# A change to a kernel

A Trainium2 kernel in Tile. Each change is traced through the code before it is run; then its result is given, and at the end why.

## The inputs

From the reference program:

~~~python
D_MODEL = 1024
BATCH = 1
SEQ = 512
DEPTH = 1
CHUNK = 64
EPS = 1e-6
HG_HEADS = 4
HG_DK = 128
HG_DV = 128
HG_WIDTH = HG_HEADS * HG_DK
HG_VWIDTH = HG_HEADS * HG_DV
DN_HEADS = 4
DN_DK = 128
DN_DV = 128
DN_KW = DN_HEADS * DN_DK
DN_VW = DN_HEADS * DN_DV
CONV_W = 4
D_FF = -(-8 * D_MODEL // (3 * 256)) * 256
IN_SIZES = (HG_WIDTH, HG_WIDTH, HG_VWIDTH, HG_VWIDTH,
            DN_KW, DN_KW, DN_VW,
            DN_VW, DN_HEADS, DN_HEADS,
            D_MODEL, D_MODEL)
IN_WIDTH = sum(IN_SIZES)
IN_SPLITS = tuple(int(s) for s in np.cumsum(IN_SIZES)[:-1])
kernel_name = "hgrn2_gdn_parallel_hybrid"
_drawn_inputs = setup_inputs
def setup_inputs(seed: int = 0) -> dict:
    key = jax.random.key(seed)
    ks = jax.random.split(key, 20)
    f32 = jnp.float32
    def nrm(k, shape, scale):
        return jax.random.normal(k, shape, f32) * scale
    def gain(k, n):
        return 1.0 + 0.02 * jax.random.normal(k, (DEPTH, n), f32)
    dt = jnp.exp(jax.random.uniform(ks[6], (DEPTH, DN_HEADS), f32, np.log(1e-3), np.log(1e-1)))
    return {
        "x": jax.random.normal(ks[0], (BATCH, SEQ, D_MODEL), f32),
        "hg_lower_bounds": nrm(ks[1], (DEPTH, HG_WIDTH), 0.1),
        "pre_mix_w": gain(ks[2], D_MODEL),
        "w_in": nrm(ks[3], (DEPTH, D_MODEL, IN_WIDTH), D_MODEL ** -0.5),
        "hg_norm_w": gain(ks[4], HG_DV),
        "conv_w": nrm(ks[5], (DEPTH, CONV_W, 2 * DN_KW + DN_VW), CONV_W ** -0.5),
        "dn_a_log": jnp.log(jax.random.uniform(ks[7], (DEPTH, DN_HEADS), f32, 1.0, 16.0)),
        "dn_dt_bias": dt + jnp.log(-jnp.expm1(-dt)),
        "dn_norm_w": gain(ks[8], DN_DV),
        "w_o_hg": nrm(ks[9], (DEPTH, HG_VWIDTH, D_MODEL), HG_VWIDTH ** -0.5),
        "w_o_dn": nrm(ks[10], (DEPTH, DN_VW, D_MODEL), DN_VW ** -0.5),
        "w_out": nrm(ks[11], (DEPTH, D_MODEL, D_MODEL), D_MODEL ** -0.5),
        "post_mix_w": gain(ks[12], D_MODEL),
        "pre_ffn_w": gain(ks[13], D_MODEL),
        "w_gate_up": nrm(ks[14], (DEPTH, D_MODEL, 2 * D_FF), D_MODEL ** -0.5),
        "w_down": nrm(ks[15], (DEPTH, D_FF, D_MODEL), D_FF ** -0.5),
        "post_ffn_w": gain(ks[16], D_MODEL),
    }
def setup_inputs(seed=0):
    import zlib
    import numpy as np
    out = dict(_drawn_inputs(seed))
    spreads = {}
    factors = {'hg_norm_w': 4.676,
     'dn_norm_w': 4.992,
     'post_mix_w': 3.503,
     'pre_ffn_w': 3.299,
     'post_ffn_w': 4.946}
    for name, (base, spread) in spreads.items():
        noise = np.random.default_rng([zlib.crc32(name.encode()), seed]).standard_normal(out[name].shape)
        drawn = base * np.exp(spread * noise) if base else spread * noise
        out[name] = __import__('jax').numpy.asarray(drawn.astype(out[name].dtype))
    for name, factor in factors.items():
        out[name] = (out[name] * factor).astype(out[name].dtype)
    return out
~~~

## The kernel

This version passes the check below. Parts that the changes do not touch are left out, as marked.

~~~python
import math
from contextlib import ExitStack, nullcontext
import numpy as np
import concourse.bass as bass
import concourse.tile as tile
from concourse import mybir
F32 = mybir.dt.float32
F32R = mybir.dt.float32r
BF16 = mybir.dt.bfloat16
U32 = mybir.dt.uint32
AF = mybir.ActivationFunctionType
ALU = mybir.AluOpType
P = 128
S = 512
D = 1024
KD = D // P
NC_ = S // P
NH = 4
DFF = 2816
NF = DFF // P
EPS = 1e-6
NEG = -30000.0
HG_LEVELS = (64, 32, 16, 8, 4, 2, 1)
HG_MASKS = (16, 8, 4, 2, 1)
OFF = dict(hg_q=0, hg_f=512, hg_i=1024, hg_g=1536, dn_q=2048, dn_k=2560, dn_v=3072,
           dn_g=3584, dn_ab=4096, m_a=4104, m_b=5128)
ORDER = ["dn_k", "dn_q", "hg_f", "dn_v", "hg_q", "dn_g", "hg_g", "m_b0", "m_b1", "m_a0", "m_a1"]
def _cols(name):
    if name in ("m_a0", "m_b0"):
        return OFF[name[:3]]
    if name in ("m_a1", "m_b1"):
        return OFF[name[:3]] + 512
    return OFF[name]
class K:
    def __init__(self, ctx, nc, tc, I, out):
        self.nc, self.tc, self.I, self.out = nc, tc, I, out
        e = ctx.enter_context
        self.cp = e(tc.tile_pool(name="cp", bufs=1))
        self.wp = e(tc.tile_pool(name="wp", bufs=1))
        self.bp = e(tc.tile_pool(name="bp", bufs=1))
        self.tp = e(tc.tile_pool(name="tp", bufs=1))
        self.dp = e(tc.tile_pool(name="dp", bufs=1, space=bass.MemoryType.DRAM))
        self.ps = e(tc.tile_pool(name="ps", bufs=1, space=bass.MemoryType.PSUM))
        self.n = self.ncol = self.nraw = 0
        self.log = {}
    def name(self, s):
        self.n += 1
        return f"{s}_{self.n}"
    def slot(self, i, shape, dt=F32):
        return self.bp.tile(shape, dt, tag=f"s{i}", name=self.name(f"s{i}"), bufs=1)
    def dct(self, shape=(P, NH, P), dt=F32):
        return self.tp.tile(list(shape), dt, tag="dct", name=self.name("dct"), bufs=9)
    def hct(self, shape=(P, NH, P), dt=F32):
        return self.tp.tile(list(shape), dt, tag="hct", name=self.name("hct"), bufs=7)
    def st(self):
        return self.tp.tile([P, NH, P], F32, tag="st", name=self.name("st"), bufs=3)
    def sm(self, shape, bufs=1):
        nm = self.name("sm")
        return self.cp.tile(shape, F32, tag=nm, name=nm, bufs=1)
    def col(self):
        if self.ncol % 16 == 0:
            self.cols = self.sm([P, 16])
        self.ncol += 1
        return self.cols[:, (self.ncol - 1) % 16:(self.ncol - 1) % 16 + 1]
    def bank(self, tag, bufs, shape):
        return self.ps.tile(list(shape), F32, tag=tag, name=self.name(tag), bufs=bufs)
    def mm_ps(self, shape=(P, 512)):
        return self.bank("mm", 3, shape)
    def dps(self, shape=(P, NH, P)):
        return self.bank("dps", 3, shape)
    def hps(self, shape=(P, NH, P)):
        return self.bank("hps", 2, shape)
    def wload(self, src, shape):
        nc = self.nc
        n = shape[1] * shape[2]
        with self.tc.high_priority():
            raw = self.wp.tile([P, 1040], F32, tag="raw", name=self.name("raw"), bufs=2)
            hi = self.wp.tile([P, 1040], F32R, tag="whi", name=self.name("whi"), bufs=3)
            lo = self.wp.tile([P, 1040], F32R, tag="wlo", name=self.name("wlo"), bufs=3)
            nc.sync.dma_start(out=raw[:, :n], in_=src)
            nc.scalar.copy(hi[:, :n], raw[:, :n])
            nc.vector.tensor_tensor(out=lo[:, :n], in0=raw[:, :n], in1=hi[:, :n].bitcast(F32),
                                    op=ALU.subtract)
        r = lambda t: t[:, :n].rearrange("p (a b) -> p a b", a=shape[1])
        return r(hi), r(lo)
    def mm3(self, ps, lh, ll, rh, rl, start, stop):
        mm = self.nc.tensor.matmul
        return [mm(ps, lh, rh, start=start, stop=False), mm(ps, lh, rl, start=False, stop=False),
                mm(ps, ll, rh, start=False, stop=stop)]
    def split(self, hi, lo, src, eng=None):
        self.nc.scalar.copy(hi, src)
        self.tt(lo, src, hi.bitcast(F32), ALU.subtract, eng)
    def dense_in(self, name, evac, x=None, fts=range(4)):
        xh, xl = x or (self.xhi, self.xlo)
        for ft in fts:
            wh, wl = self.wload(self.I["w_in_a"][ORDER.index(name) * 4 + ft], (P, KD, P))
            ps = self.mm_ps()
            for k in range(KD):
                for m in self.mm3(ps, wh[:, k, :], wl[:, k, :], xh[k // 4][:, k % 4, :], xl[k // 4][:, k % 4, :],
                                  k == 0, k == KD - 1):
                    self.log.setdefault(name, []).append(m)
            with self.tc.high_priority():
                evac(ft, ps)
        return m
    def sigmoid(self, out, in_, tmp=None):
        a = self.nc.scalar.activation
        t = tmp if tmp is not None else out
        a(t, in_, AF.Exp, scale=-1.0)
        a(t, t, AF.Ln, bias=self.one)
        a(out, t, AF.Exp, scale=-1.0)
    def tt(self, out, a, b, op, eng=None):
        (eng or self.nc.vector).tensor_tensor(out=out, in0=a, in1=b, op=op)
    def stt(self, out, a, s, b, op0, op1):
        self.nc.vector.scalar_tensor_tensor(out=out, in0=a, scalar=s, in1=b, op0=op0, op1=op1)
    def consts(self):
        nc, I = self.nc, self.I
        nc.scalar.preload_act_table_set("natural_log_exp_and_others")
        self.onesr = self.cp.tile([P, P], F32R, name="onesr")
        self.first = nc.vector.memset(self.onesr.bitcast(F32), 1.0)
        self.one = self.cp.tile([P, 1], F32, name="one")
        nc.vector.memset(self.one, 1.0)
        self.eps = self.cp.tile([P, 1], F32, name="eps")
        nc.vector.memset(self.eps, EPS)
        self.lnqs = self.cp.tile([P, 1], F32, name="lnqs")
        nc.vector.memset(self.lnqs, -0.5 * math.log(128.0))
        self.pmw = self.cp.tile([P, KD], F32, name="pmw")
        nc.gpsimd.dma_start(out=self.pmw, in_=I["pre_mix_w"])
        ncm = 3 + len(HG_MASKS)
        self.cm = self.cp.tile([P, ncm, P], F32, name="cm")
        self.ident, self.triu, self.negm = (self.cm[:, i, :] for i in range(3))
        self.hgm = {h: self.cm[:, 3 + i, :] for i, h in enumerate(HG_MASKS)}
        self.cw = self.cp.tile([P, 12, 4], F32, name="cw")
        self.hnw = self.cp.tile([P, 1], F32, name="hnw")
        self.dnw = self.cp.tile([P, 1], F32, name="dnw")
        self.albc = self.cp.tile([P, 2, 4], F32, name="albc")
        self.lbraw = self.cp.tile([P, 4], F32, name="lbraw")
    def load_consts(self):
        nc, I = self.nc, self.I
        nc.sync.dma_start(out=self.cm[:, 1:], in_=I["cmat"][:, 1:])
        nc.gpsimd.dma_start(out=self.cw, in_=I["conv_w"])
        nc.gpsimd.dma_start(out=self.hnw, in_=I["hg_norm_w"])
        nc.gpsimd.dma_start(out=self.dnw, in_=I["dn_norm_w"])
        nc.gpsimd.dma_start(out=self.lbraw, in_=I["hg_lower_bounds"])
        nc.gpsimd.dma_start(out=self.albc[:, 0, :], in_=I["dn_a_log"].partition_broadcast(P))
        nc.gpsimd.dma_start(out=self.albc[:, 1, :], in_=I["dn_dt_bias"].partition_broadcast(P))
    def start(self):
        nc, I = self.nc, self.I
        V, A = nc.vector, nc.scalar
# ... lines 149 to 156 left out
        for k in range(KD):
# ... lines 158 to 160 left out
            if k % 2 == 0:
                raw, hi, lo = (self.wp.tile([P, 1040], F32 if t == "raw" else F32R, tag=t, name=self.name(t), bufs=n)
# ... lines 163 to 182 left out
        A.activation(self.rstd, self.ssq, AF.Ln, scale=1.0 / D, bias=self.eps)
        A.activation(self.rstd, self.rstd, AF.Exp, scale=-0.5)
# ... lines 185 to 213 left out
    def normalise(self):
        self.xhi = [self.slot(i, [P, 4, S], F32R) for i in range(2)]
        self.xlo = [self.slot(2 + i, [P, 4, S], F32R) for i in range(2)]
        for k in range(KD):
            g, j = k // 4, k % 4
            x, h, pw = self.xr[g][:, j, :], self.xhi[g][:, j, :], self.pmw[:, k:k + 1]
            self.tt(x, x, self.rbc, ALU.mult, self.nc.gpsimd)
            self.nc.scalar.activation(h, x, AF.Copy, scale=pw)
            self.stt(self.xlo[g][:, j, :], x, pw, h.bitcast(F32), ALU.mult, ALU.subtract)
    def small_hg(self):
        nc = self.nc
        V, A = nc.vector, nc.scalar
# ... lines 226 to 242 left out
        A.activation(self.ln1m, lb, AF.Ln, scale=-1.0, bias=self.one)
        self.tt(self.dAB, self.ln1m, self.lnlb, ALU.subtract)
    def gates(self):
        nc = self.nc
        V, A = nc.vector, nc.scalar
# ... lines 248 to 254 left out
        A.activation(e, e, AF.Ln, bias=self.one)
# ... lines 256 to 264 left out
        A.activation(ea, ea, AF.Ln, bias=self.one)
# ... lines 266 to 270 left out
        self.tt(self.Gm, self.Gm, lnb.rearrange("p c h -> p (c h)"), ALU.subtract)
        gp = self.dps((16, P))
        nc.tensor.matmul(gp, g, self.triu, start=True, stop=True)
        gs = self.sm([16, P])
        A.copy(gs, gp)
        gd = self.dp.tile([16 * P], F32, name="gd")
        nc.gpsimd.dma_start(out=gd.rearrange("(a b) -> a b", a=16), in_=gs)
        self.gb = self.slot(8, [P, NC_, NH, P])
        self.gdma = nc.gpsimd.dma_start(out=self.gb.rearrange("p c h t -> p (c h t)"), in_=gd.partition_broadcast(P))
    def gates_late(self):
        V, A = self.nc.vector, self.nc.scalar
        self.gl = self.sm([P, NC_, 4])
        V.tensor_copy(self.gl, self.gb[:, :, :, P - 1])
        self.egl = self.sm([P, NC_, 4])
        A.activation(self.egl, self.gl, AF.Exp)
        self.kdw = self.sm([P, NC_, 4])
        self.tt(self.kdw, self.gl, self.Gm.rearrange("p (c h) -> p c h", c=NC_), ALU.subtract)
        A.activation(self.kdw, self.kdw, AF.Exp)
    def conv_evac(self, y, base, scale=None):
        def f(h, ps):
            if scale is not None:
                t = self.dct((P, 512))
                self.tt(t, ps, scale, ALU.mult)
                ps = t
            w = lambda j: self.cw[:, base + h, j:j + 1]
            self.nc.scalar.activation(y[:, h, :], ps, AF.Copy, scale=w(3))
            for s in (1, 2, 3):
                self.stt(y[:, h, s:], ps[:, :S - s], w(3 - s), y[:, h, s:], ALU.mult, ALU.add)
        return f
    def silu(self, y):
        for h in range(0, NH, 2):
            t = self.dct((P, 512)), self.dct((P, 512))
            for i in range(2):
                self.sigmoid(t[i], y[:, h + i, :])
                self.tt(y[:, h + i, :], y[:, h + i, :], t[i], ALU.mult)
    def colsum(self, sq, ct, ps, n=512, after=None):
        hi, lo = ct((P, n), F32R), ct((P, n), F32R)
        self.split(hi, lo, sq)
        ps = ps((P, n))
        with self.tc.issue_after(after.ins) if after else nullcontext():
            self.nc.tensor.matmul(ps, self.onesr, hi, start=True, stop=False)
            self.nc.tensor.matmul(ps, self.onesr, lo, start=False, stop=True)
        return ps
    def l2(self, y, qscale, after):
        nc = self.nc
        A = nc.scalar
        for h in range(NH):
            t = self.dct((P, 512))
            A.activation(t, y[:, h, :], AF.Square)
            ps = self.colsum(t, self.dct, self.dps, after=after[h])
            A.activation(t, ps, AF.Ln, bias=self.eps)
            if qscale:
                A.activation(t, t, AF.Exp, scale=-0.5, bias=self.lnqs)
            else:
                A.activation(t, t, AF.Exp, scale=-0.5)
            self.tt(y[:, h, :], y[:, h, :], t, ALU.mult)
    def dn_scratch(self):
        nc = self.nc
        z = self.dct((P, P))
        with self.tc.issue_after(self.gdma.ins):
            nc.gpsimd.memset(z, 0.0)
        t3 = [self.dp.tile([NC_ * NH, P + 1, P], F32, name=f"scr{i}") for i in range(3)]
        self.full = [t[:, :P, :].rearrange("h j i -> j h i") for t in t3]
        self.blk = lambda i, d, m, n, s=1: bass.AP(t3[i].tensor, t3[i].offset + d,
                                                   [[32 * P + 32, 4 * NC_ * NH], [s * P, m], [1, n]])
        nc.gpsimd.dma_start(out=self.full[2], in_=z.unsqueeze(1).to_broadcast([P, NC_ * NH, P]))
    def dn_decay(self, c):
        lm = self.dct()
        gmb = self.Gm[:, c * 4:c * 4 + 4].unsqueeze(2).to_broadcast([P, NH, P])
        self.tt(lm, self.gb[:, c], gmb, ALU.subtract)
        self.stt(lm, lm, 0.0, self.negm.unsqueeze(1).to_broadcast([P, NH, P]), ALU.min, ALU.add)
        self.nc.scalar.activation(lm, lm, AF.Exp)
        return lm
    def dn_early(self):
        nc = self.nc
        self.B = self.slot(9, [P, NC_, NH, P])
        self.U = self.slot(10, [P, NC_, NH, P])
        w = self.slot(15, [P, 2048])
        Bb = w[:, :1024].rearrange("p (i j) -> p i j", i=32)
        for c in range(NC_):
            self.dn_kk(c)
            if c % 2:
                hs = slice(c * NH - NH, c * NH + NH)
                nc.gpsimd.dma_start(out=self.full[0][:, hs], in_=self.B[:, c - 1:c + 1].rearrange("p c h t -> p (c h) t"))
        for i in range(2):
            nc.gpsimd.dma_start(out=Bb[i * 64:i * 64 + 64], in_=self.blk(0, 0, 32, 32))
        with self.tc.high_priority():
            self.dn_sub(Bb, w[:, 1024:1536].rearrange("p (i j) -> p i j", i=32), w[:, 1536:])
    def dn_kk(self, c):
        nc = self.nc
        cs = slice(c * P, c * P + P)
        lm = self.dn_decay(c)
        ps = self.dps()
        for h in range(NH):
            nc.tensor.matmul(ps[:, h, :], self.kT[:, h, cs], self.kT[:, h, cs], start=True, stop=True)
        self.tt(self.B[:, c], ps, lm, ALU.mult)
    def dn_sub(self, Bb, R, tmp):
        nc = self.nc
        V = nc.vector
        with self.tc.issue_after(self.first.ins):
            V.memset(R, 0.0)
        for i in range(2):
# ... lines 373 to 385 left out
    def dn_inv(self, between):
        nc = self.nc
        A, T = nc.scalar, nc.tensor
        CS = range(NC_)
        B, U = ([x[:, c] for c in CS] for x in (self.B, self.U))
        T0 = self.slot(14, [P, NC_, NH, P])
        Tm = [T0[:, c] for c in CS]
        between = iter(between)
        now = self.tc.high_priority
        def products(*lst):
            with now(), self.tc.issue_after(next(between).ins):
                for o, l, r in lst:
                    T.matmul(o, l, r, start=True, stop=True)
        halves = [(slice(i, i + 32), slice(i + 32, i + 64)) for i in (0, 64)]
        for L, _ in halves:
            nc.gpsimd.dma_start(out=T0[L, :, :, L].rearrange("p c h t -> p (c h) t"), in_=self.full[1][L, :, L])
        for c in (0, 2):
            hs = slice(c * NH, c * NH + 2 * NH)
            nc.gpsimd.dma_start(out=self.U[:, c:c + 2].rearrange("p c h t -> p (c h) t"), in_=self.full[2][:, hs])
        P1 = []
        for c in CS:
            ps = self.dps()
            P1.append(self.dct())
            for L, H in halves:
                products(*((ps[H, h, :32], B[c][L, h, H], Tm[c][L, h, L]) for h in range(NH)))
                with now():
                    A.copy(P1[c][H, :, :32].rearrange("p h (q e) -> p h e q", e=2),
                           ps[H, :, :32].rearrange("p h (e q) -> p h e q", e=2))
        for c in CS:
            ps = self.dps()
            for L, H in halves:
                products(*((ps[L, h, :32], P1[c][H, h, :32], U[c][H, h, H]) for h in range(NH)))
                with now():
                    A.mul(U[c][L, :, H], ps[L, :, :32], -1.0)
        for c in CS:
            ps = self.dps()
            with now(), self.tc.issue_after(next(between).ins):
                for h in range(NH):
                    T.transpose(ps[:64, h, :64], U[c][:64, h, :64], self.ident[:64, :64])
            Tm[c] = self.dct()
            with now():
                A.copy(Tm[c][:64, :, :64], ps[:64, :, :64])
        H = slice(64, P)
        L = slice(0, 64)
        P1 = []
        for c in CS:
            ps = self.dps()
            products(*((ps[H, h, L], B[c][L, h, H], Tm[c][L, h, L]) for h in range(NH)))
            P1.append(self.dct())
            with now():
                A.copy(P1[c][H, :, L], ps[H, :, L])
        for c in CS:
            ps = self.dps()
            products(*((ps[L, h, L], P1[c][H, h, L], U[c][H, h, H]) for h in range(NH)))
            with now():
                A.mul(U[c][L, :, H], ps[L, :, L], -1.0)
    def dn_prep(self, c):
        nc = self.nc
        A, T = nc.scalar, nc.tensor
        cs = slice(c * P, c * P + P)
        lm = self.dn_decay(c)
        ps = self.dps()
        for h in range(NH):
            T.matmul(ps[:, h, :], self.kT[:, h, cs], self.qT[:, h, cs], start=True, stop=True)
        self.tt(self.B[:, c], ps, lm, ALU.mult)
        ps = self.dps()
        for h in range(NH):
            T.transpose(ps[:, h, :], self.kT[:, h, cs], self.ident)
        eg = self.gb[:, c]
        A.activation(eg, eg, AF.Exp)
        self.stt(self.kT[:, :, cs], self.kT[:, :, cs], -1.0, eg, ALU.mult, ALU.mult)
        self.tt(self.qT[:, :, cs], self.qT[:, :, cs], eg, ALU.mult)
        self.tt(self.gb[:, c], ps, self.kdw[:, c, :].unsqueeze(2).to_broadcast([P, NH, P]), ALU.mult)
    def dn_step(self, c):
        nc = self.nc
        V, A, T = nc.vector, nc.scalar, nc.tensor
        cs = slice(c * P, c * P + P)
        ps = self.dps()
# ... lines 464 to 468 left out
        Y = self.dct()
        A.copy(Y, ps)
        ps = self.dps()
# ... lines 472 to 481 left out
        if c < NC_ - 1:
# ... lines 483 to 486 left out
            if c:
                for h in range(NH):
                    self.stt(Sn[:, h, :], self.Sd[:, h, :], self.egl[:, c, h:h + 1], ps[:, h, :],
                             ALU.mult, ALU.add)
            else:
                V.tensor_copy(Sn, ps)
            self.Sd = Sn
        return self.head_norm(c, o, self.gdn, self.odn, self.dct, self.dps)
    def head_norm(self, c, o, gate, dst, ct, ps):
        nc = self.nc
        A = nc.scalar
        cs = slice(c * P, c * P + P)
        r = ct((P, 512))
        A.activation(r, o.rearrange("p h t -> p (h t)"), AF.Square)
        og = ct()
        self.tt(og, o, gate[:, :, cs], ALU.mult)
        yield
        sp = self.colsum(r, ct, ps)
        A.activation(r, sp, AF.Ln, scale=1.0 / P, bias=self.eps)
        A.activation(r, r, AF.Exp, scale=-0.5)
        self.tt(og, og, r.rearrange("p (h t) -> p h t", h=NH), ALU.mult)
        hi, lo = dst
        self.split(hi[:, :, cs], lo[:, :, cs], og)
    def hg_prep(self):
        nc = self.nc
        V, A = nc.vector, nc.scalar
        f = self.hf
        self.hk = self.slot(13, [P, NC_, NH, P])
        for c in range(NC_):
            fc, kc = f[:, c], self.hk[:, c]
            e = self.hct()
            A.activation(e, fc, AF.Abs)
            A.activation(e, e, AF.Exp, scale=-1.0)
            A.activation(e, e, AF.Ln, bias=self.one)
            self.stt(kc, fc, 0.0, e, ALU.max, ALU.add)
            self.stt(fc, fc, 0.0, e, ALU.min, ALU.subtract)
            z = self.hct()
            for h in range(NH):
                A.activation(kc[:, h, :], kc[:, h, :], AF.Exp, scale=-1.0, bias=self.ln1m[:, h:h + 1])
                A.activation(z[:, h, :], fc[:, h, :], AF.Abs, bias=self.dAB[:, h:h + 1])
                V.tensor_scalar(out=fc[:, h, :], in0=fc[:, h, :], scalar1=self.ln1m[:, h:h + 1],
                                scalar2=self.lnlb[:, h:h + 1], op0=ALU.add, op1=ALU.max)
            A.activation(z, z, AF.Exp, scale=-1.0)
            A.activation(z, z, AF.Ln, bias=self.one)
            self.tt(z, z, fc, ALU.add)
            for h in range(NH):
                V.tensor_tensor_scan(out=fc[:, h, :], data0=self.onesr.bitcast(F32), data1=z[:, h, :], initial=0.0,
                                     op0=ALU.mult, op1=ALU.add)
    def hg_attn(self, c, out):
        nc = self.nc
        V, A, T = nc.vector, nc.scalar, nc.tensor
        b, k, q = self.hf[:, c], self.hk[:, c], self.hq[:, c]
        AT = self.hct()
        out.append(AT)
        pr = self.hct()
        self.tt(pr, k, q, ALU.mult, nc.gpsimd)
        ps = self.colsum(pr.rearrange("p h t -> p (h t)"), self.hct, self.hps)
        self.tt(AT, ps.rearrange("p (h t) -> p h t", h=NH), self.ident.unsqueeze(1).to_broadcast([P, NH, P]), ALU.mult)
        v = lambda x: x.rearrange("p h (n two) -> p h n two", two=2)
        bv, qv, kv, av = v(b), v(q), v(k), v(AT)
        E = self.hct((P, NH, 64))
        self.tt(E, bv[:, :, :, 1], bv[:, :, :, 0], ALU.subtract, nc.gpsimd)
        A.activation(E, E, AF.Exp)
        self.tt(E, E, qv[:, :, :, 1], ALU.mult)
        self.tt(E, E, kv[:, :, :, 0], ALU.mult)
        ps = self.colsum(E.rearrange("p h n -> p (h n)"), self.hct, self.hps, 256)
        V.copy_predicated(av[:, :, :, 1], self.hgm[1].rearrange("p (n two) -> p n two", two=2)[:, :, 1].bitcast(U32)
                          .unsqueeze(1).to_broadcast([P, NH, 64]), ps.rearrange("p (h n) -> p h n", h=NH))
        yield
        for lev in HG_LEVELS[:-1]:
            v = lambda x: x.rearrange("p h (n two t) -> p (h n) two t", two=2, t=lev)
            n = NH * P // (2 * lev)
            E = self.hct()
            Ev, bv, qv, kv = v(E), v(b), v(q), v(k)
            ref = bv[:, :, 0, lev - 1:lev].to_broadcast([P, n, lev])
            self.tt(Ev[:, :, 1, :], bv[:, :, 1, :], ref, ALU.subtract, nc.gpsimd)
            self.tt(Ev[:, :, 0, :], ref, bv[:, :, 0, :], ALU.subtract, nc.gpsimd)
            A.activation(E, E, AF.Exp)
            self.tt(Ev[:, :, 1, :], Ev[:, :, 1, :], qv[:, :, 1, :], ALU.mult)
            self.tt(Ev[:, :, 0, :], Ev[:, :, 0, :], kv[:, :, 0, :], ALU.mult)
            ps = self.hps()
            if lev >= 32:
                for i in range(0, P, 2 * lev):
                    for h in range(NH):
                        T.matmul(ps[i:i + lev, h, :lev], E[:, h, i:i + lev], E[:, h, i + lev:i + 2 * lev],
                                 start=True, stop=True)
                    A.copy(AT[i:i + lev, :, i + lev:i + 2 * lev], ps[i:i + lev, :, :lev])
                yield
                continue
            for h in range(NH):
                T.matmul(ps[:, h, :], E[:, h, :], E[:, h, :], start=True, stop=True)
            V.copy_predicated(AT, self.hgm[lev].bitcast(U32).unsqueeze(1).to_broadcast([P, NH, P]), ps)
            yield
    def hg_step(self, c, AT):
        nc = self.nc
        V, A, T = nc.vector, nc.scalar, nc.tensor
        b, k, q = self.hf[:, c], self.hk[:, c], self.hq[:, c]
        vv = lambda h: self.vhg[:, c, h * P:h * P + P]
        o = self.hps()
        for h in range(NH):
            T.matmul(o[:, h, :], vv(h), AT[:, h, :], start=(h == 0), stop=(c == 0), skip_group_check=True)
        if c < NC_ - 1:
            kd = self.hct()
            self.tt(kd, b[:, :, P - 1:P].to_broadcast([P, NH, P]), b, ALU.subtract, nc.gpsimd)
            A.activation(kd, kd, AF.Exp)
            self.tt(kd, kd, k, ALU.mult)
            ps = self.hps()
            for h in range(NH):
                T.transpose(ps[:, h, :], kd[:, h, :], self.ident)
            kt = self.hct()
            A.copy(kt, ps)
            ps = self.hps()
            for h in range(NH):
                T.matmul(ps[:, h, :], kt[:, h, :], vv(h), start=True, stop=True)
        A.activation(b, b, AF.Exp)
        if c:
            self.tt(q, q, b, ALU.mult)
            for h in range(NH):
                T.matmul(o[:, h, :], self.Sh[:, h, :], q[:, h, :], start=False, stop=True, skip_group_check=True)
        if c < NC_ - 1:
            Sn = self.st()
            if c:
                for h in range(NH):
                    self.stt(Sn[:, h, :], self.Sh[:, h, :], b[:, h, P - 1:P], ps[:, h, :],
                             ALU.mult, ALU.add)
            else:
                V.tensor_copy(Sn, ps)
            self.Sh = Sn
        return self.head_norm(c, o, self.ghg, self.ohg, self.hct, self.hps)
    def gate_evac(self, g, w):
        def f(h, ps):
            t = g[:, h, :]
            self.sigmoid(t, ps)
            self.stt(t, ps, w, t, ALU.mult, ALU.mult)
        return f
    def mixers(self):
        nc = self.nc
        V, A = nc.vector, nc.scalar
        cm = lambda t: (lambda h, ps: A.copy(t[:, :, h, :], ps.rearrange("p (c t) -> p c t", c=NC_)))
        run = lambda g: [None for _ in g]
        self.kT = self.slot(11, [P, NH, S])
        self.dense_in("dn_k", self.conv_evac(self.kT, 4, self.rbc), self.u)
        self.normalise()
        with self.tc.issue_after(self.lasta.ins), self.tc.issue_after(self.lastv.ins):
            self.gates()
            self.small_hg()
        self.dn_scratch()
        self.silu(self.kT)
        self.hf = self.slot(6, [P, NC_, NH, P])
        self.dense_in("hg_f", cm(self.hf), fts=range(2))
        self.l2(self.kT, False, [self.log["hg_f"][i] for i in (30, 34, 38, 42)])
        self.dn_early()
        self.dense_in("hg_f", cm(self.hf), fts=range(2, 4))
        self.gates_late()
        self.qT = self.slot(12, [P, NH, S])
        self.dense_in("dn_q", self.conv_evac(self.qT, 0))
        self.silu(self.qT)
        self.vT = self.slot(7, [P, NH, S])
        self.dense_in("dn_v", self.conv_evac(self.vT, 8))
        self.l2(self.qT, True, [self.log["dn_v"][i] for i in (38, 50, 62, 74)])
        self.gdn = self.slot(5, [P, NH, S])
        self.dense_in("dn_g", self.gate_evac(self.gdn, self.dnw))
        early, eg = {}, {}
        def qe(i, ps):
            early[i] = self.hct((P, 512))
            A.copy(early[i], ps)
        def gge(i, ps):
            eg[i] = self.hct((P, 512))
            self.sigmoid(eg[i], ps)
            self.stt(eg[i], ps, self.hnw, eg[i], ALU.mult, ALU.mult)
        self.hg_prep()
        self.silu(self.vT)
        self.dense_in("hg_q", qe)
        self.dense_in("hg_g", gge, fts=range(2))
        self.dn_inv((self.log["hg_q"] + self.log["hg_g"])[43::3])
        for c in range(NC_):
            self.dn_prep(c)
        self.odn = [self.slot(14 + i, [P, NH, S], F32R) for i in range(2)]
        prev = None
        for c in range(NC_):
            n = self.dn_step(c)
            next(n)
            if prev:
                run(prev)
            prev = n
        run(prev)
        early_b = self.dp.tile([4, P, S], F32, name="early_b")
        def gate_out(ft, ps):
            t = self.hct((P, 512))
            self.sigmoid(t, ps)
            nc.gpsimd.dma_start(out=early_b[ft], in_=t)
        self.dense_in("m_b0", gate_out)
        self.hq = self.slot(11, [P, NC_, NH, P])
        self.ghg = self.slot(12, [P, NH, S])
        for i in range(4):
            nc.gpsimd.tensor_copy(self.hq[:, :, i, :], early[i].rearrange("p (c t) -> p c t", c=NC_))
        for i in range(2):
            nc.gpsimd.tensor_copy(self.ghg[:, i, :], eg[i])
        at = []
        run(self.hg_attn(0, at))
        self.dense_in("hg_g", self.gate_evac(self.ghg, self.hnw), fts=range(2, 4))
        self.ohg = [self.slot(7 + i, [P, NH, S], F32R) for i in range(2)]
        for c in range(NC_):
            nxt = self.hg_attn(c + 1, at) if c + 1 < NC_ else iter(())
            for _ in range(3):
                next(nxt, None)
            n = self.hg_step(c, at[c])
            next(n)
            run(nxt)
            run(n)
        self.mb = [self.slot(9 + i, [P, NH, S]) for i in range(2)]
        nc.gpsimd.dma_start(out=self.mb[0], in_=early_b.rearrange("f p t -> p f t"))
        def y_dn(ft, ps):
            y = self.mb[ft // 4][:, ft % 4, :]
            if ft < 4:
                self.tt(y, ps, y, ALU.mult)
            else:
                A.copy(y, ps)
        self.y_proj(0, self.odn, y_dn)
        def gate_b(ft, ps):
            self.sigmoid(ps, ps)
            y = self.mb[1][:, ft, :]
            self.tt(y, ps, y, ALU.mult)
        self.dense_in("m_b1", gate_b)
        self.ma = [self.slot((6, 13)[i], [P, NH, S]) for i in range(2)]
        for i in range(2):
            self.dense_in(f"m_a{i}", lambda ft, ps: self.sigmoid(self.ma[i][:, ft, :], ps))
    def y_proj(self, m, o, evac):
        for ch in range(4):
            wh, wl = self.wload(self.I["w_o"][m, ch], (P, 4, 256))
            for f2 in range(2):
                sl = slice(f2 * P, f2 * P + P)
                ps = self.mm_ps()
                for k in range(4):
                    self.mm3(ps, wh[:, k, sl], wl[:, k, sl], o[0][:, k, :], o[1][:, k, :], k == 0, k == 3)
                evac(ch * 2 + f2, ps)
    def y_hg(self, ft, ps):
        t = self.ma[ft // 4][:, ft % 4, :]
        self.tt(t, ps, t, ALU.mult)
        self.tt(t, t, self.mb[ft // 4][:, ft % 4, :], ALU.add)
        self.split(self.mhi[ft // 4][:, ft % 4, :], self.mlo[ft // 4][:, ft % 4, :], t)
    def merge(self):
        self.mhi = [self.slot(i, [P, 4, S], F32R) for i in range(2)]
        self.mlo = [self.slot(2 + i, [P, 4, S], F32R) for i in range(2)]
        self.y_proj(1, self.ohg, self.y_hg)
    def rstd_of(self, parts, n):
        A = self.nc.scalar
        r, bias = self.col(), self.eps
        if len(parts) == 2:
            bias = self.col()
            self.nc.vector.tensor_scalar(out=bias, in0=parts[0], scalar1=1.0 / n, scalar2=EPS, op0=ALU.mult, op1=ALU.add)
        A.activation(r, parts[-1], AF.Ln, scale=1.0 / n, bias=bias)
        A.activation(r, r, AF.Exp, scale=-0.5)
        return r
    def out_proj(self):
        nc = self.nc
        A, T = nc.scalar, nc.tensor
# ... lines 744 to 749 left out
        W = []
# ... lines 751 to 768 left out
        def mms(c, ps, nh, ks):
            ts = slice(c * P, c * P + P)
            for k in ks:
                wh, wl = (w[:, k % 2, :] for w in W[nh * 4 + k // 2])
                mh, ml = self.mhi[k // 4][:, k % 4, ts], self.mlo[k // 4][:, k % 4, ts]
                T.matmul(ps, mh, wh, start=k == 0, stop=False)
                T.matmul(ps, mh, wl, start=False, stop=False)
                T.matmul(ps, ml, wh, start=False, stop=k == KD - 1)
        def post(c, v):
            ts = slice(c * P, c * P + P)
            for nh in range(2):
                ps = self.dps()
                for j in range(4):
                    T.transpose(ps[:, j, :], v[nh][:, j * P:j * P + P], self.ident)
                self.split(self.vhi[nh][:, :, ts], self.vlo[nh][:, :, ts], ps)
# ... lines 784 to 814 left out
    def operand(self, src):
        if self.half is None:
            self.half = [self.wp.tile([P, 1040], F32R, tag=t, name=self.name(t), bufs=3) for t in ("whi", "wlo")]
            o = [t[:, :512] for t in self.half]
        else:
            o = [t[:, 512:1024] for t in self.half]
            self.half = None
        self.split(o[0], o[1], src)
        return o
    def block_sums(self, A, tmp, dst):
        hi, lo = A
        H, L = slice(256, 512), slice(0, 256)
# ... lines 827 to 829 left out
        S_ = [([], []) for _ in range(4)]
        for j in (slice(0, 2), slice(2, 4)):
            def block(i, t, eng=None):
                a = tmp()
                self.tt(a, hi[i][:, j, t].bitcast(F32), lo[i][:, j, t].bitcast(F32), ALU.add, eng)
                return a
            def put(i, src):
                d = dst(i, j)
                self.split(d[0], d[1], src)
                for o, x in zip(S_[i], d):
                    o += [x[:, 0], x[:, 1]]
# ... lines 841 to 853 left out
    def winograd(self, raw, A, c12, c21, c22):
        nc = self.nc
        with self.tc.high_priority(offset=200):
            B11, _, B22, B21 = (raw[:, i] for i in range(4))
            t13, t24 = (self.wp.tile([P, 1040], F32, tag="raw", name=self.name("raw"), bufs=2)[:, :1024]
# ... lines 859 to 862 left out
            W = [[t.rearrange("p (k f) -> p k f", k=4) for t in self.operand(x)]
# ... lines 864 to 868 left out
        def first():
            prod(0, "A11", X, True)
            with now():
                nc.scalar.copy(s1, X)
            prod(1, "S1", Wb, True)
            with now():
                self.tt(s15, Wb, s1, ALU.add)
        def second():
            prod(2, "S2", Y, True)
            with now():
                self.tt(s16, Y, s1, ALU.add)
            prod(3, "A12", X, False)
            prod(4, "S3", Y, False)
            with now():
                self.tt(c22, Y, s15, ALU.add)
            prod(5, "S4", Wb, False)
            with now():
                self.tt(c12, Wb, s16, ALU.add)
        def third():
            prod(6, "A22", Y, False)
            with now():
                self.tt(c21, Y, s1, ALU.add)
        return X, first, second, third
    def product(self, i, W, A, ps, start):
        wh, wl = W
        ah, al = A
        mm = self.nc.tensor.matmul
        for k in range(4):
            mm(ps, wh[:, k, :], ah[k], start=start and k == 0, stop=False, skip_group_check=True)
            mm(ps, wh[:, k, :], al[k], start=False, stop=False, skip_group_check=True)
            mm(ps, wl[:, k, :], ah[k], start=False, stop=k == 3, skip_group_check=True)
    def ftmp(self):
        if self.fhalf is None:
            self.fhalf = self.hct((P, 512))
            return self.fhalf[:, :256]
        t, self.fhalf = self.fhalf[:, 256:], None
        return t
    def ffn(self):
        nc = self.nc
        A = nc.scalar
        self.half = self.fhalf = None
        gt = []
        def gslot(i):
            if i % 4 == 0:
                gt.append(self.slot((4, 13, 11, 12, 14, 15)[i // 4], [P, 4, S]))
            return gt[i // 4][:, i % 4, :]
        def mms(ps, w, ts):
            for k in range(KD):
                self.mm3(ps[:, ts], w[0][:, k, :], w[1][:, k, :], self.vhi[k // 4][:, k % 4, ts],
                         self.vlo[k // 4][:, k % 4, ts], k == 0, k == KD - 1)
        load = lambda ft, gu: self.wload(self.I["w_gu"][ft, gu], (P, KD, P))
        def evac(t, g, u):
            with self.tc.high_priority():
                self.sigmoid(t, g)
                self.tt(t, t, g, ALU.mult)
                self.tt(t, t, u, ALU.mult)
# ... lines 925 to 934 left out
        L = self.block_sums((self.vhi, self.vlo), lambda: next(sp), lambda i, j: (so[i][:, 0, j], so[i][:, 1, j]))
# ... lines 936 to 974 left out
    def down(self):
        nc = self.nc
        A, T, g = nc.scalar, nc.tensor, nc.gpsimd
        L, H = slice(0, 256), slice(256, 512)
        KT = 4
        now = self.tc.high_priority
        def left(k, half):
            with self.tc.high_priority():
                t = self.hct((P, 2, 256), F32R)
                self.split(t[:, 0], t[:, 1], self.gt[k // 4][:, k % 4, half * 256:half * 256 + 256])
            return t
        def prod(ps, a, w, c, st, sp, n=slice(0, 512), off=0):
            ts = slice(c % 2 * P, c % 2 * P + P)
            gh, gl = a[:, 0, ts], a[:, 1, ts]
            cols = slice(off + n.start, off + n.stop)
            T.matmul(ps[:, n], gh, w[0][:, cols], start=st, stop=False, skip_group_check=True)
            T.matmul(ps[:, n], gh, w[1][:, cols], start=False, stop=False, skip_group_check=True)
            T.matmul(ps[:, n], gl, w[0][:, cols], start=False, stop=sp, skip_group_check=True)
        def load(k):
            return [x[:, 0] for x in self.wload(self.I["w_down"][k], (P, 1, D))]
# ... lines 995 to 1001 left out
        def square(src, acc):
            A.activation(self.dct((P, 512))[:, :src.shape[-1]], src, AF.Square, accum_out=acc)
        def residual(o, r, h, pool=False):
            if pool:
                A.activation(o, o, AF.Copy, scale=r)
                self.tt(o, o, h, ALU.add, g)
            else:
                self.stt(o, o, r, h, ALU.mult, ALU.add)
        def finish(c, ps):
            for nh in range(2):
                square(ps[nh], sq[c][nh])
                self.tt(fc(c, nh), ps[nh], w1[nh], ALU.mult)
            r = self.rstd_of(sq[c], D)
            for nh in range(2):
                residual(fc(c, nh), r, self.h[c][nh])
                nc.sync.dma_start(out=self.out[c, :, nh * 512:nh * 512 + 512], in_=fc(c, nh))
        ps = {(c, nh): self.dps((P, 512)) if c * 2 + nh < 3 else self.mm_ps() for c in range(2) for nh in range(2)}
# ... lines 1019 to 1024 left out
        held = [[self.slot(i, [P, 2, D], F32R) for i in js] for js in ((8, 9), (10, 0))]
        late = []
        for k in range(NF):
# ... lines 1028 to 1030 left out
            else:
                i = k - NF + KT
                with now():
                    raw = self.wp.tile([P, 1040], F32, tag="raw", name=self.name("raw"), bufs=2)[:, :D]
# ... lines 1035 to 1049 left out
        bias, r, parts = self.col(), self.col(), [self.col() for _ in range(2)]
# ... lines 1051 to 1054 left out
        Z = [self.mm_ps() for _ in range(2)]
# ... lines 1056 to 1066 left out
        A.activation(r, parts[1], AF.Ln, scale=1.0 / D, bias=bias)
        A.activation(r, r, AF.Exp, scale=-0.5)
        for nh, n in ((1, slice(0, 512)), (0, L), (0, H)):
            o = fc(3, nh)[:, n]
            residual(o, r, self.h[3][nh][:, n], n is L)
            nc.sync.dma_start(out=self.out[3, :, nh * 512 + n.start:nh * 512 + n.stop], in_=o)
    def run(self):
        for f in (self.consts, self.start, self.mixers, self.merge, self.out_proj, self.ffn, self.down):
            f()
# ... lines 1076 to 1110 left out
def kernel(**inputs):
# ... lines 1112 to 1115 left out
    arrays, I = {}, {}
    for n, a in layouts(inputs).items():
        arrays[f"in_{n}_dram"] = a
        I[n] = nc.dram_tensor(f"in_{n}_dram", a.shape, mybir.dt.from_np(a.dtype), kind="ExternalInput").ap()
    out = nc.dram_tensor("out_0_dram", (1, S, D), F32, kind="ExternalOutput").ap()
# ... lines 1121 to 1126 left out
~~~

## The check

Each version is built for the chip and then run in the instruction-level simulator with its race detector on. The run must end, and the outputs must be finite and agree with the reference within bounds. A version can fail by a data race, a semaphore race, a deadlock, NaN or inf, wrong values, a read of memory that it has not written, or a refusal by the build. The simulator fills memory that was never written with NaN and refuses most reads of bytes that still belong to an earlier tile. Tile gives a tile its slot at its first write; tiles of one tag take their slots in the order in which the code first writes them, while other ready work may be reordered; a deadlock over slots is found when the kernel is built.

## Change 1, to the kernel above

~~~diff
--- before.py
+++ after.py
@@ -52,6 +52,8 @@
         return self.tp.tile(list(shape), dt, tag="dct", name=self.name("dct"), bufs=9)
     def hct(self, shape=(P, NH, P), dt=F32):
         return self.tp.tile(list(shape), dt, tag="hct", name=self.name("hct"), bufs=7)
+    def spill(self):
+        return self.tp.tile([P, 512], F32, tag="out", name=self.name("out"), bufs=1)
     def st(self):
         return self.tp.tile([P, NH, P], F32, tag="st", name=self.name("st"), bufs=3)
     def sm(self, shape, bufs=1):
@@ -319,11 +321,10 @@
             A.activation(t, y[:, h, :], AF.Square)
             ps = self.colsum(t, self.dct, self.dps, after=after[h])
             A.activation(t, ps, AF.Ln, bias=self.eps)
-            if qscale:
-                A.activation(t, t, AF.Exp, scale=-0.5, bias=self.lnqs)
-            else:
+            e = A.activation(t, t, AF.Exp, scale=-0.5, bias=self.lnqs) if qscale else \
                 A.activation(t, t, AF.Exp, scale=-0.5)
-            self.tt(y[:, h, :], y[:, h, :], t, ALU.mult)
+            m = nc.vector.tensor_tensor(out=y[:, h, :], in0=y[:, h, :], in1=t, op=ALU.mult)
+        return e, m
     def dn_scratch(self):
         nc = self.nc
         z = self.dct((P, P))
@@ -532,7 +533,18 @@
             for h in range(NH):
                 V.tensor_tensor_scan(out=fc[:, h, :], data0=self.onesr.bitcast(F32), data1=z[:, h, :], initial=0.0,
                                      op0=ALU.mult, op1=ALU.add)
-    def hg_attn(self, c, out):
+    def hg_decay(self, c, lev):
+        v = lambda x: x.rearrange("p h (n two t) -> p (h n) two t", two=2, t=lev)
+        n = NH * P // (2 * lev)
+        E = self.hct()
+        Ev, bv, kv = v(E), v(self.hf[:, c]), v(self.hk[:, c])
+        ref = bv[:, :, 0, lev - 1:lev].to_broadcast([P, n, lev])
+        self.tt(Ev[:, :, 1, :], bv[:, :, 1, :], ref, ALU.subtract, self.nc.gpsimd)
+        self.tt(Ev[:, :, 0, :], ref, bv[:, :, 0, :], ALU.subtract, self.nc.gpsimd)
+        self.nc.scalar.activation(E, E, AF.Exp)
+        self.tt(Ev[:, :, 0, :], Ev[:, :, 0, :], kv[:, :, 0, :], ALU.mult)
+        return E
+    def hg_attn(self, c, out, decays={}):
         nc = self.nc
         V, A, T = nc.vector, nc.scalar, nc.tensor
         b, k, q = self.hf[:, c], self.hk[:, c], self.hq[:, c]
@@ -555,15 +567,9 @@
         yield
         for lev in HG_LEVELS[:-1]:
             v = lambda x: x.rearrange("p h (n two t) -> p (h n) two t", two=2, t=lev)
-            n = NH * P // (2 * lev)
-            E = self.hct()
-            Ev, bv, qv, kv = v(E), v(b), v(q), v(k)
-            ref = bv[:, :, 0, lev - 1:lev].to_broadcast([P, n, lev])
-            self.tt(Ev[:, :, 1, :], bv[:, :, 1, :], ref, ALU.subtract, nc.gpsimd)
-            self.tt(Ev[:, :, 0, :], ref, bv[:, :, 0, :], ALU.subtract, nc.gpsimd)
-            A.activation(E, E, AF.Exp)
+            E = decays[lev] if lev in decays else self.hg_decay(c, lev)
+            Ev, qv = v(E), v(q)
             self.tt(Ev[:, :, 1, :], Ev[:, :, 1, :], qv[:, :, 1, :], ALU.mult)
-            self.tt(Ev[:, :, 0, :], Ev[:, :, 0, :], kv[:, :, 0, :], ALU.mult)
             ps = self.hps()
             if lev >= 32:
                 for i in range(0, P, 2 * lev):
@@ -582,20 +588,20 @@
         V, A, T = nc.vector, nc.scalar, nc.tensor
         b, k, q = self.hf[:, c], self.hk[:, c], self.hq[:, c]
         vv = lambda h: self.vhg[:, c, h * P:h * P + P]
-        o = self.hps()
+        o = self.dps()
         for h in range(NH):
             T.matmul(o[:, h, :], vv(h), AT[:, h, :], start=(h == 0), stop=(c == 0), skip_group_check=True)
         if c < NC_ - 1:
-            kd = self.hct()
+            kd = self.dct()
             self.tt(kd, b[:, :, P - 1:P].to_broadcast([P, NH, P]), b, ALU.subtract, nc.gpsimd)
             A.activation(kd, kd, AF.Exp)
             self.tt(kd, kd, k, ALU.mult)
-            ps = self.hps()
+            ps = self.dps()
             for h in range(NH):
                 T.transpose(ps[:, h, :], kd[:, h, :], self.ident)
-            kt = self.hct()
+            kt = self.dct()
             A.copy(kt, ps)
-            ps = self.hps()
+            ps = self.dps()
             for h in range(NH):
                 T.matmul(ps[:, h, :], kt[:, h, :], vv(h), start=True, stop=True)
         A.activation(b, b, AF.Exp)
@@ -612,7 +618,7 @@
             else:
                 V.tensor_copy(Sn, ps)
             self.Sh = Sn
-        return self.head_norm(c, o, self.ghg, self.ohg, self.hct, self.hps)
+        return self.head_norm(c, o, self.ghg, self.ohg, self.dct, self.dps)
     def gate_evac(self, g, w):
         def f(h, ps):
             t = g[:, h, :]
@@ -634,31 +640,35 @@
         self.silu(self.kT)
         self.hf = self.slot(6, [P, NC_, NH, P])
         self.dense_in("hg_f", cm(self.hf), fts=range(2))
-        self.l2(self.kT, False, [self.log["hg_f"][i] for i in (30, 34, 38, 42)])
+        norm = self.l2(self.kT, False, [self.log["hg_f"][i] for i in (30, 34, 38, 42)])
         self.dn_early()
         self.dense_in("hg_f", cm(self.hf), fts=range(2, 4))
-        self.gates_late()
+        with self.tc.issue_after(norm[0].ins), self.tc.issue_after(norm[1].ins):
+            self.gates_late()
         self.qT = self.slot(12, [P, NH, S])
         self.dense_in("dn_q", self.conv_evac(self.qT, 0))
         self.silu(self.qT)
         self.vT = self.slot(7, [P, NH, S])
         self.dense_in("dn_v", self.conv_evac(self.vT, 8))
-        self.l2(self.qT, True, [self.log["dn_v"][i] for i in (38, 50, 62, 74)])
         self.gdn = self.slot(5, [P, NH, S])
         self.dense_in("dn_g", self.gate_evac(self.gdn, self.dnw))
-        early, eg = {}, {}
+        self.l2(self.qT, True, [self.log["dn_g"][i] for i in (6, 18, 30, 42)])
+        early_q, early_g, early_b = (self.dp.tile([n, P, S], F32, name=f"early_{t}") for n, t in ((4, "q"), (2, "g"), (4, "b")))
         def qe(i, ps):
-            early[i] = self.hct((P, 512))
-            A.copy(early[i], ps)
+            t = self.spill()
+            A.copy(t, ps)
+            nc.gpsimd.dma_start(out=early_q[i], in_=t)
         def gge(i, ps):
-            eg[i] = self.hct((P, 512))
-            self.sigmoid(eg[i], ps)
-            self.stt(eg[i], ps, self.hnw, eg[i], ALU.mult, ALU.mult)
+            t = self.spill()
+            self.sigmoid(t, ps)
+            self.stt(t, ps, self.hnw, t, ALU.mult, ALU.mult)
+            nc.gpsimd.dma_start(out=early_g[i], in_=t)
         self.hg_prep()
         self.silu(self.vT)
         self.dense_in("hg_q", qe)
         self.dense_in("hg_g", gge, fts=range(2))
         self.dn_inv((self.log["hg_q"] + self.log["hg_g"])[43::3])
+        early_e = {lev: self.hg_decay(0, lev) for lev in HG_LEVELS[:5]}
         for c in range(NC_):
             self.dn_prep(c)
         self.odn = [self.slot(14 + i, [P, NH, S], F32R) for i in range(2)]
@@ -670,20 +680,18 @@
                 run(prev)
             prev = n
         run(prev)
-        early_b = self.dp.tile([4, P, S], F32, name="early_b")
         def gate_out(ft, ps):
-            t = self.hct((P, 512))
+            t = self.spill()
             self.sigmoid(t, ps)
             nc.gpsimd.dma_start(out=early_b[ft], in_=t)
         self.dense_in("m_b0", gate_out)
         self.hq = self.slot(11, [P, NC_, NH, P])
         self.ghg = self.slot(12, [P, NH, S])
-        for i in range(4):
-            nc.gpsimd.tensor_copy(self.hq[:, :, i, :], early[i].rearrange("p (c t) -> p c t", c=NC_))
-        for i in range(2):
-            nc.gpsimd.tensor_copy(self.ghg[:, i, :], eg[i])
+        for c in range(NC_):
+            nc.gpsimd.dma_start(out=self.hq[:, c], in_=early_q[:, :, c * P:c * P + P].rearrange("f p t -> p f t"))
+        nc.gpsimd.dma_start(out=self.ghg[:, :2], in_=early_g.rearrange("f p t -> p f t"))
         at = []
-        run(self.hg_attn(0, at))
+        run(self.hg_attn(0, at, early_e))
         self.dense_in("hg_g", self.gate_evac(self.ghg, self.hnw), fts=range(2, 4))
         self.ohg = [self.slot(7 + i, [P, NH, S], F32R) for i in range(2)]
         for c in range(NC_):
~~~

### Trace

1. The diff, hunk by hunk.
- `spill`: new tag "out" in `tp`, [128, 512] fp32, bufs=1, 2048 B per partition.
- `l2`: the same instructions; returns the last Exp and the last multiply.
- `hg_decay`: split out of `hg_attn`; one "hct" tile E; reads `hf[:, c]`, `hk[:, c]`.
- `hg_attn` loop: takes E from `decays` when present; the k multiply now precedes the q multiply.
- `hg_step`: o and both ps move from "hps" (2 banks) to "dps" (3); kd, kt and the `head_norm` temporaries move from "hct" (7 slots) to "dct" (9).
- `mixers`: `gates_late` issued after `norm`; `l2(qT)` moved behind `dn_g`; DRAM tiles `early_q`, `early_g`, `early_b`; `qe`, `gge`, `gate_out` go through `spill`; five `early_e` tiles; `hq` and `ghg[:, :2]` filled by DMA.

2. Does "hct" run out in `hg_attn(0, at, early_e)`? `HG_LEVELS[:5]` is 64, 32, 16, 8, 4: five tiles, each live until its matmuls in the level loop. `hg_prep`'s e and z tiles are released before that. The old `early`, `eg` and `gate_out` users of the tag are gone. The start of `hg_attn(0)` in order of first write:
- AT is created first, but its first write is `self.tt(AT, ps..., ident...)`, after the colsum.
- `pr` is written by GpSimd: 6 live.
- `colsum` makes `hi, lo = ct(...), ct(...)`. `self.nc.scalar.copy(hi, src)` takes the seventh slot.
- `self.tt(lo, src, hi.bitcast(F32), ALU.subtract, eng)` needs an eighth.

3. Can any of the seven be freed without `lo`?
- `pr` is `src` of the instruction that writes `lo`, so it is held.
- `hi` is read by that same instruction, so it is held.
- `early_e[64]` is accessed by the q multiply, by `T.matmul(ps[i:i+lev, h, :lev], E..., E...)`, and by nothing else. The following `A.copy(AT[...], ps)` reads the PSUM tile, not E.

So E[64] is released once those matmuls run. They need `hq` and an "hps" bank. The "hps" tiles in code order are: colsum ps A (two matmuls, the second reads `lo`), colsum ps B (256 wide), level-64 ps C. Tiles of one tag are first written in code order, so C comes after A and B.

4. Following A and B. A's first write is `matmul(ps, onesr, hi, start=True)`, which needs only `hi`, so A gets bank 1. B's first write is the matmul on hi2. That is an "hct" tile written after `lo`, AT and E1 in code order. The chain: C follows B, B needs hi2, hi2 follows `lo`, `lo` needs a slot, and the slot comes only from E[64] after C. E[32], E[16], E[8] and E[4] feed later "hps" tiles and are stuck in the same way. With bufs=2, C would also need A's bank, which is released only after the `lo` matmul and the AT multiply. The cycle holds on every schedule.

5. How did the passing code fit? It held `early` (4) and `eg` (2), six tiles, but the `nc.gpsimd.tensor_copy` lines into `hq` and `ghg` released them before `hg_attn` needed slots, and those copies need no "hct" tile. The new long-lived tiles are consumed inside `hg_attn`, behind the two colsums. The peak there is 5 + pr + hi + lo = 8. The second colsum has 5 + AT + E1 + hi2 + lo2 = 9. Both exceed 7. The line `bufs=7` in `hct` is not in the diff as changed, so the count stands.

6. Could the scheduler postpone some `early_e` writes so that fewer are held? They are written in code before `pr`, under the same tag, so all five are first written before `pr`. No reordering reduces the count.

7. Space. "out" adds 2048 B per partition to `tp`. The full sum cannot be formed, since `start`, `out_proj` and `down` are partly left out. A partial count: 16 slots × 8192 = 131072; dct 9 × 2048 = 18432; hct 14336; st 6144; wp 8 × 4160 = 33280; cm 4096; onesr 512. That totals 207872, and 209920 with "out". The Trainium skill, "SBUF — State Buffer", gives about 208 KiB (212992 B) usable. That leaves about 3,000 B for cw (192), the small columns and `sm` tiles (gs 512, gl/egl/kdw 192, others unseen). The margin is thin, and a refusal for space cannot be shown from the printed lines. The tag name "out" may also exist in omitted lines, which is not guessed at.

8. `hg_step` on "dps", c = 1. o takes bank 1, the transpose ps bank 2, the state ps bank 3. Bank 2 is released by `A.copy(kt, ps)`, bank 3 by the `Sn` update, and o by the Square and the `og` multiply before the `yield`. The colsum `sp` then finds a bank. "dct" holds kd, kt, r, og, hi, lo: 6 of 9. For c = 3 only o and sp are used. The `start=(h == 0)` pattern on o clears only o's own bank, and the other tiles' `start=True` matmuls go to other banks. This part fits.

9. `spill` with one slot. Write, DMA out, release, next write; Tile orders these on the tile. All sources are SBUF and all DMAs are fp32 to fp32 on GpSimd. The PSUM reads are by ScalarE and VectorE, with one PSUM input per `stt`. `dn_inv` issues products after `hg_q`/`hg_g` matmuls, which wait on "mm" banks freed by `qe`. `qe` waits only on the previous spill DMA, which needs no `dn_inv` product, though it shares the GpSimd queue with `dn_inv`'s loads. No cycle is visible here.

10. DMAs back. `early_q[:, :, cP:cP+P]` as "p f t" is [128, 4, 128] and matches `hq[:, c]`. All four f are written by `qe`. `early_g` gives [128, 2, 512] into `ghg[:, :2]`; heads 2 and 3 come from the later `dense_in`. Every byte is written before it is read.

11. Values of `early_e`. They read `hf[:, 0]` after `hg_prep`'s scan and before `A.activation(b, b, AF.Exp)` in `hg_step(0)`. The q and k multiplies touch disjoint halves of E, so their order does not matter. The default `decays={}` is never mutated.

12. `l2(qT)` indices 6, 18, 30, 42 lie within the 96 matmuls of `dn_g`, which is traced earlier. `norm[0]` is a ScalarE instruction and `norm[1]` a VectorE one; both are traced before `gates_late`, so the edges point backward.

13. Weighing. The slot cycle of steps 2 to 6 is certain and is found when the kernel is built. A space refusal (step 7) is possible and could come earlier, but the printed lines do not establish it. The forecast is a deadlock over the "hct" slots at `lo` of the first colsum in `hg_attn(0)`.

Verdict before the run: it deadlocks (chance of passing: 3 in 100).

### Result

The version deadlocked.

~~~text
DeadlockException: Deadlock detected!
Tile hct_376_2428 (needed by I-2430, InstTensorTensor from kernel.py::114) is waiting for a slot of tag 'hct' of pool 'tp' (bufs=7); all of that tag's slots are held by hct_286_1979, hct_287_1984, hct_288_1989, hct_289_1994, hct_290_1999, hct_374_2425, hct_375_2427.
Tile s6_539_3317 (needed by I-3350, InstActivation from kernel.py::110) is waiting for a slot of tag 's6' of pool 'bp' (bufs=1); all of that tag's slots are held by s6_92_672.
Tile mm_556_3427 (needed by I-3428, InstMatmult from kernel.py::90) is waiting for a slot of tag 'mm' of pool 'ps' (bufs=3); all of that tag's slots are held by mm_544_3325, mm_548_3359, mm_552_3393.
Tile whi_566_3524 (needed by I-3527, InstTensorCopy from kernel.py::83) is waiting for a slot of tag 'whi' of pool 'wp' (bufs=3); all of that tag's slots are held by whi_554_3422, whi_558_3456, whi_562_3490.
Tile raw_577_3595 (needed by I-3598, InstDMACopy from kernel.py::82) is waiting for a slot of tag 'raw' of pool 'wp' (bufs=2); all of that tag's slots are held by raw_565_3523, raw_569_3557.
If the tiles on a line above must be live at the same time, raise bufs= for their tag or give some of them another tag.
  line 1129, in kernel: with _tile.TileContext(nc) as tc:
~~~

## Trying a fix

Steps 2 to 5 found this: hct_286 to hct_290 are the five `early_e` tiles, hct_374 is `pr`, hct_375 is `hi`, and hct_376 is the refused `lo`. The other lines follow. Moving both `colsum` pairs to "dct" keeps all five decays within seven slots.

~~~diff
--- before.py
+++ after.py
@@ -553,5 +553,5 @@
         pr = self.hct()
         self.tt(pr, k, q, ALU.mult, nc.gpsimd)
-        ps = self.colsum(pr.rearrange("p h t -> p (h t)"), self.hct, self.hps)
+        ps = self.colsum(pr.rearrange("p h t -> p (h t)"), self.dct, self.hps)
         self.tt(AT, ps.rearrange("p (h t) -> p h t", h=NH), self.ident.unsqueeze(1).to_broadcast([P, NH, P]), ALU.mult)
         v = lambda x: x.rearrange("p h (n two) -> p h n two", two=2)
@@ -562,5 +562,5 @@
         self.tt(E, E, qv[:, :, :, 1], ALU.mult)
         self.tt(E, E, kv[:, :, :, 0], ALU.mult)
-        ps = self.colsum(E.rearrange("p h n -> p (h n)"), self.hct, self.hps, 256)
+        ps = self.colsum(E.rearrange("p h n -> p (h n)"), self.dct, self.hps, 256)
         V.copy_predicated(av[:, :, :, 1], self.hgm[1].rearrange("p (n two) -> p n two", two=2)[:, :, 1].bitcast(U32)
                           .unsqueeze(1).to_broadcast([P, NH, 64]), ps.rearrange("p (h n) -> p h n", h=NH))
~~~

"hct" now holds five decays, `pr` and AT, then AT and the adjacent-pair E once `pr` is free: seven at most. The "dct" pairs are released before `hg_step` opens kd, kt, r and og, so nine slots suffice. No space is added. A tag "out" clash in left-out lines, or a later fault hidden by this deadlock, remains possible but less likely than a pass. Chance of passing: 82 in 100.

The patched version passed the check.

The run confirms that with both `colsum` pairs in "dct" the build completes and the check passes; the patched version was not run on a chip. The patch cures the fault and keeps all five early decays, `spill` and the move of `hg_step`. It gives up some separation: the pairs of all four chunks now share the nine "dct" slots with `hg_step`. Neither of its two lines was tested alone.

## Why change 1 failed

The rule comes from the code and the check's description: tag "hct" has `bufs=7`, tiles of one tag are first written in code order, and a slot returns only when its tile's last access is done. So the instructions that could free a slot must not all depend on the tile that waits for it, whether through data or through the order of slots; standing later in the code is not enough to block them.

Before the change, the `nc.gpsimd.tensor_copy` lines protected the same `pr` and `colsum` lines: they freed the six held tiles without needing an "hct" slot.

On a chip. The build stops while the instructions are being ordered, so no program exists and nothing reaches a chip.

The trace in hindsight. Step 2 decided it with the count 5 + `pr` + `hi` = 7 and `lo` as the eighth; steps 3, 4 and 6 closed the ways out. Step 3's "and by nothing else" leaves out `hg_decay`'s own accesses to E[64]; they come earlier and do not change when the slot returns. Step 5's second overflow (5 + 4 = 9) was not reached. The patched version removes it by moving the second `hi` and `lo` to "dct", which leaves five decays, `AT` and the 64-wide `E`: exactly seven. Step 7 rested on left-out allocations; its sums recount to 207872 and 209920. The patched version keeps `spill`, so its build settles the space doubt, and its run shows, in the simulator, that the shared GpSimd queue of step 9 does not block.

To carry over. When a change computes tiles early and holds them in a tag until a later consumer, add those held tiles to the same-tag temporaries live before that consumer runs and compare the peak with `bufs`. Then check whether any holder can be released without the tile that waits.
